# A change to a kernel

A Trainium2 kernel in Tile. Each change is traced through the code before it is run; then its result is given, and at the end why.

## The inputs

From the reference program:

~~~python
D_MODEL = 1024
BATCH = 1
SEQ = 2048
DEPTH = 2
GRID_W = 64
CTX_LEN = 256
N_GROUPS = 4
BRANCH_W = D_MODEL // N_GROUPS
D_MIX = N_GROUPS * BRANCH_W
HEAD_DIM = 64
EPS = 1e-6
ROPE_BASE = 10000.0
GLA_HEADS = BRANCH_W // HEAD_DIM
GLA_DV = HEAD_DIM
GLA_DK = HEAD_DIM // 2
GLA_RANK = 16
GLA_TAU = 16.0
GLA_CHUNK = 64
FNET_GROUPS = 4
FNET_GW = BRANCH_W // FNET_GROUPS
SWA_HEADS = BRANCH_W // HEAD_DIM
SWA_KV_HEADS = 2
SWA_GROUP = SWA_HEADS // SWA_KV_HEADS
SWA_WINDOW = 128
SWA_BLOCK = 128
NA_HEADS = BRANCH_W // HEAD_DIM
NA_KH_MAX = 8
NA_KW = 16
PROJ_WIDTH = (4 * GLA_HEADS * GLA_DK + 2 * GLA_RANK + 2 * BRANCH_W
              + 2 * BRANCH_W
              + 2 * BRANCH_W + 2 * SWA_KV_HEADS * HEAD_DIM
              + 4 * BRANCH_W)
kernel_name = "hybrid_parallel_group_flow_trunk"
_drawn_inputs = setup_inputs
def setup_inputs(seed: int = 0) -> dict:
    key = jax.random.key(seed)
    ks = jax.random.split(key, 20)
    def nrm(k, shape, s):
        return jax.random.normal(k, shape, jnp.float32) * s
    return {
        "x": nrm(ks[0], (BATCH, SEQ, D_MODEL), 1.0),
        "c": nrm(ks[1], (BATCH, D_MODEL), 1.0),
        "ctx": nrm(ks[2], (BATCH, CTX_LEN, D_MODEL), 1.0),
        "c_ctx": nrm(ks[3], (D_MODEL,), 1.0),
        "norm_w": 1.0 + nrm(ks[4], (DEPTH, D_MODEL), 0.02),
        "ada_w": nrm(ks[5], (DEPTH, D_MODEL, 3 * D_MODEL), 0.5 * D_MODEL ** -0.5),
        "ada_b": nrm(ks[6], (DEPTH, 3 * D_MODEL), 0.02),
        "w_in": nrm(ks[7], (DEPTH, D_MODEL, PROJ_WIDTH), D_MODEL ** -0.5),
        "w_out": nrm(ks[8], (DEPTH, D_MIX, D_MODEL), D_MIX ** -0.5),
        "gla_dec_w": nrm(ks[9], (DEPTH, 2, GLA_RANK, GLA_HEADS * GLA_DK), GLA_RANK ** -0.5),
        "gla_dec_b": nrm(ks[10], (DEPTH, 2, GLA_HEADS * GLA_DK), 0.5),
        "gla_out_norm": 1.0 + nrm(ks[11], (DEPTH, GLA_DV), 0.02),
        "fnet_w": nrm(ks[12], (DEPTH, BRANCH_W, BRANCH_W), BRANCH_W ** -0.5),
        "swa_q_norm": 1.0 + nrm(ks[13], (DEPTH, HEAD_DIM), 0.02),
        "swa_k_norm": 1.0 + nrm(ks[14], (DEPTH, HEAD_DIM), 0.02),
        "swa_sink": nrm(ks[15], (DEPTH, SWA_HEADS), 0.5),
        "na_q_norm": 1.0 + nrm(ks[16], (DEPTH, HEAD_DIM), 0.02),
        "na_k_norm": 1.0 + nrm(ks[17], (DEPTH, HEAD_DIM), 0.02),
        "na_rel_bias": nrm(ks[18], (DEPTH, NA_HEADS, 2 * NA_KH_MAX - 1, 2 * NA_KW - 1), 0.1),
    }
def setup_inputs(seed=0):
    import zlib
    import numpy as np
    out = dict(_drawn_inputs(seed))
    spreads = {}
    factors = {'ctx': 3.676,
     'norm_w': 8.0,
     'ada_b': 3.374,
     'gla_out_norm': 8.0,
     'swa_q_norm': 8.0,
     'swa_k_norm': 8.0,
     'swa_sink': 8.0,
     'na_q_norm': 8.0,
     'na_k_norm': 8.0,
     'na_rel_bias': 8.0}
    for name, (base, spread) in spreads.items():
        noise = np.random.default_rng([zlib.crc32(name.encode()), seed]).standard_normal(out[name].shape)
        drawn = base * np.exp(spread * noise) if base else spread * noise
        out[name] = __import__('jax').numpy.asarray(drawn.astype(out[name].dtype))
    for name, factor in factors.items():
        out[name] = (out[name] * factor).astype(out[name].dtype)
    return out
~~~

## The kernel

This version passes the check below. Parts that the changes do not touch are left out, as marked.

~~~python
from contextlib import ExitStack
import numpy as np
import concourse.bass as bass
import concourse.tile as tile
from concourse import mybir
F32 = mybir.dt.float32
F32R = mybir.dt.float32r
U8 = mybir.dt.uint8
I32 = mybir.dt.int32
AF = mybir.ActivationFunctionType
ALU = mybir.AluOpType
PSUM = bass.MemoryType.PSUM
AX = mybir.AxisListType
D = 1024
KB = 8
SUB = 256
NSUB = 9
NT = 18
EPS = 1e-6
NEG = -1e30
RANGE = 70.0
HPB = 3
# ... lines 23 to 28 left out
RG_ROWS = ((0, 12), (4, 20), (12, 28), (20, 32))
CG_COL = (0, 8, 24, 32)
CG_TYPE = (0, 1, 1, 2)
class Kern:
    def __init__(self, nc, tc, a, dbg=None):
        self.nc, self.tc, self.a, self.dbg = nc, tc, a, dbg
        self.mod, self.y, self.sg, self.xsrc, self.xdst, self.nsink = {}, {}, {}, {}, {}, {}
    def scr(self, name, shape):
        if self.dbg is not None and any(name.startswith(d) for d in self.dbg):
            t = self.nc.dram_tensor("dbg_" + name, shape, F32, kind="ExternalOutput").ap()
            return t
        return self.nc.dram_tensor("scr_" + name, shape, F32, kind="Internal").ap()
    def build(self, upto=99):
        nc, tc, a = self.nc, self.tc, self.a
        with ExitStack() as ctx:
            self.const = ctx.enter_context(tc.tile_pool(name="const", bufs=1))
            self.hp = ctx.enter_context(tc.tile_pool(name="hp", bufs=HPB))
            self.wp = ctx.enter_context(tc.tile_pool(name="wp", bufs=2))
            self.xp = ctx.enter_context(tc.tile_pool(name="xp", bufs=2))
            self.ev = ctx.enter_context(tc.tile_pool(name="ev", bufs=2))
            self.sm = ctx.enter_context(tc.tile_pool(name="sm", bufs=4))
            self.pp = ctx.enter_context(tc.tile_pool(name="pp", bufs=2, space=PSUM))
            self.pS = ctx.enter_context(tc.tile_pool(name="pS", bufs=1, space=PSUM))
            self.pm = ctx.enter_context(tc.tile_pool(name="pm", bufs=2, space=PSUM))
            self.py = ctx.enter_context(tc.tile_pool(name="py", bufs=1, space=PSUM))
# ... lines 54 to 56 left out
    def cload(self, name, shape, src, dt=F32):
# ... lines 58 to 78 left out
        def bc(name, n, bufs=1):
# ... lines 80 to 92 left out
    def ada(self, L, parts, pool):
# ... lines 94 to 98 left out
        for part in parts:
            lo, n = (0, 16) if part == 0 else (16, 8)
# ... lines 101 to 125 left out
    def rstd(self, ss, n, scale, tag=""):
# ... lines 127 to 140 left out
    def load_w(self, src):
        nc = self.nc
        lo = self.wp.tile([128, KB, 256], F32R, tag="wlo", name="wlo", bufs=2)
        hi = self.wp.tile([128, KB, 256], F32R, tag="whi", name="whi", bufs=2)
# ... lines 145 to 157 left out
    def prep_h(self, L, s, save):
# ... lines 159 to 161 left out
        st = 1 if s == 0 else 0
        for t in range(2):
# ... lines 164 to 173 left out
            rb = self.sm.tile([128, 128], F32, tag="rb", name="rb", bufs=1)
            nc.vector.tensor_copy(out=rb, in_=rs.to_broadcast([128, 128]))
            nc.tensor.matmul(p1[:, 128:256], rb, self.idn, start=True, stop=True)
            nc.vector.tensor_tensor(out=x, in0=x, in1=p1[:, 128:256].rearrange("p (o c) -> p o c", o=1).to_broadcast([128, KB, 128]), op=ALU.mult)
            for k in range(KB):
                nc.vector.tensor_scalar(out=x[:, k], in0=x[:, k], scalar1=self.mod[L, "am"][:, k, st:st + 1],
                                        scalar2=self.mod[L, "bm"][:, k, st:st + 1], op0=ALU.mult, op1=ALU.add)
            nc.scalar.copy(hh[:, :, c], x)
            nc.vector.tensor_tensor(out=hl[:, :, c], in0=x, in1=hh[:, :, c], op=ALU.subtract)
# ... lines 183 to 185 left out
    def reload_h(self, s):
        nc = self.nc
        hh = self.hp.tile([128, KB, SUB], F32R, tag="hh", name="hh2")
        hl = self.hp.tile([128, KB, SUB], F32R, tag="hl", name="hl2")
        for t in range(2):
            c = slice(t * 128, t * 128 + 128)
            x = self.xp.tile([128, KB, 128], F32, tag="xa", name="x2")
            nc.sync.dma_start(x, self.sh[s][:, :, c])
            nc.scalar.copy(hh[:, :, c], x)
            (nc.gpsimd if t else nc.vector).tensor_tensor(out=hl[:, :, c], in0=x, in1=hh[:, :, c], op=ALU.subtract)
        return hh, hl
    def project(self, L, name, s, h, w):
# ... lines 198 to 200 left out
        if name in ("aqk", "ag", "bg", "cg", "dg"):
            ps = self.pp.tile([128, 2, SUB], F32, tag="p", name="ps")
            for b in range(2):
                c = slice(b * 128, b * 128 + 128)
                self.mm3(ps[:, b], lambda k: wh[:, k, c], lambda k: wl[:, k, c], lambda k: hh[:, k], lambda k: hl[:, k])
            e = self.ev.tile([128, 2, SUB], F32, tag="e", name="ev")
            if name == "aqk":
                nc.scalar.activation(out=e[:, 1], in_=ps[:, 0], func=AF.Copy, scale=32.0 ** -0.5)
                nc.scalar.copy(e[:, 0], ps[:, 1])
                nc.sync.dma_start(self.skq[s], e)
# ... lines 211 to 217 stand in the diff
            for k in range(KB):
                nc.tensor.matmul(ps[0:64, 0:SUB], wh[:, k], hh[:, k], start=(k == 0), stop=False)
                nc.tensor.matmul(ps[0:64, 0:SUB], wh[:, k], hl[:, k], start=False, stop=(k == KB - 1))
            e = self.ev.tile([128, 2, SUB], F32, tag="e", name="ev")
            nc.scalar.copy(e[0:64, 0], ps[0:64, 0:SUB])
# ... lines 223 to 225 left out
        for t in range(2):
            c = slice(t * 128, t * 128 + 128)
            self.mm3(ps[:, t], lambda k: hh[:, k, c], lambda k: hl[:, k, c], lambda k: wh[:, k], lambda k: wl[:, k])
        e = self.ev.tile([128, 2, SUB], F32, tag="e", name="ev")
        if name in ("av", "bv"):
            nc.scalar.copy(e, ps)
# ... lines 232 to 273 stand in the diff
        sq = self.ev.tile([128, 2, n], F32, tag="sq", name="nsq", padded_shape=[128, 2, 256])
        nc.scalar.activation(out=sq, in_=ps, func=AF.Square)
        ss = self.sm.tile([128, 2 * nh], F32, tag=f"ss{nh}", name="ss")
        nc.vector.tensor_reduce(out=ss.rearrange("p (t h) -> p t h", t=2), in_=sq.rearrange("p t (h d) -> p t h d", d=64), op=ALU.add, axis=AX.X)
        rs = self.rstd(ss, 2 * nh, 1.0 / 64)
        nc.vector.tensor_tensor(out=sq, in0=ps, in1=w.rearrange("p (o d) -> p o d", o=1).to_broadcast([128, 2, n]), op=ALU.mult)
        rsb = rs.rearrange("p (t h o) -> p t h o", t=2, o=1).to_broadcast([128, 2, nh, 64])
# ... lines 281 to 285 left out
        rt = self.ev.tile([128, 2, 2, 64], F32, tag="rt", name="rt", bufs=1)
        nc.sync.dma_start(rt, self.a["rope"][s - 1])
        for t in range(2):
            co = rt[:, t, 0].rearrange("p (o d) -> p o d", o=1).to_broadcast([128, nh, 64])
            nc.vector.tensor_tensor(out=e[:, t].rearrange("p (h d) -> p h d", d=64), in0=xn[:, t].rearrange("p (h d) -> p h d", d=64), in1=co, op=ALU.mult)
        sw = self.ev.tile([128, 2, n], F32, tag="sw", name="sw", padded_shape=[128, 2, 256], bufs=1)
        for t in range(2):
            xv = xn[:, t].rearrange("p (h a f d) -> p h a f d", a=2, f=2, d=16)
            sv = sw[:, t].rearrange("p (h a f d) -> p h a f d", a=2, f=2, d=16)
            si = rt[:, t, 1].rearrange("p (a f d) -> p a f d", a=2, f=2)
            for f in range(2):
                sn = si[:, :, f].rearrange("p (o a) d -> p o a d", o=1).to_broadcast([128, nh, 2, 16])
                nc.vector.tensor_tensor(out=sv[:, :, :, f], in0=xv[:, :, :, 1 - f], in1=sn, op=ALU.mult)
        nc.gpsimd.tensor_tensor(out=e, in0=e, in1=sw, op=ALU.add)
    def gla_fast(self, L, s, head, pool):
        nc = self.nc
        full = not (s == 0 and L == 1)
        kq, av, sa = head
        pc = self.pm.tile([128, 2, 2, 128], F32, tag="m", name="pc")
        for t in range(2):
            for d in range(2):
                nc.tensor.matmul(pc[:, d, t], sa[:, t, d * 128:d * 128 + 128], self.ucum[:, d], start=True, stop=True)
# ... lines 308 to 317 left out
        for x, sg, i in ((A, -1.0, 1), (B, 1.0, 0)):
# ... lines 319 to 323 left out
        for t in range(2):
            T = 2 * s + t
# ... lines 326 to 373 left out
    def gla_heads(self, subs, pool, bufs=2):
        nc = self.nc
        sa = pool.tile([128, len(subs), 2, 256], F32, tag="sa", name="sa", bufs=1)
# ... lines 377 to 396 left out
    def gla_slow(self, L, s, pool):
        nc = self.nc
        full = not (s == 0 and L == 1)
        kq, av, sa = self.gla_heads([s], pool, 1)[0]
# ... lines 401 to 443 left out
        for t in range(2):
            T = 2 * s + t
# ... lines 446 to 515 left out
    def gla_guard(self, L):
# ... lines 517 to 526 left out
        ok = nc.values_load(fi[0:1, 0:1], min_val=0, max_val=1)
        with tc.If(ok < 1):
            with tc.tile_pool(name=f"gs{L}", bufs=1) as pool:
# ... lines 530 to 532 left out
    def gla_bwd(self, L, pool):
        nc = self.nc
        sb = None
        won = pool.tile([128, 256], F32, tag="won", name="won", bufs=1)
        nc.sync.dma_start(won, self.a["won"][L].rearrange("(o d) -> o d", o=1).to_broadcast([128, 256]))
        for T in [1, 0] + list(range(17, 1, -1)):
            full = not (T < 2 and L == 1)
            rec = pool.tile([128, 644], F32, tag="brec", name="brec", bufs=3)
            if full:
                nc.sync.dma_start(rec[:, 0:642], self.so[T][:, 0:642])
            else:
                nc.sync.dma_start(rec[:, 256:512], self.so[T][:, 256:512])
                nc.sync.dma_start(rec[:, 640:642], self.so[T][:, 640:642])
            if full:
                o = rec[:, 0:256]
                if sb is not None:
                    po = self.py.tile([128, 512], F32, tag="y", name="pob")
                    sbe = pool.tile([128, 256], F32, tag="sbe", name="sbe", bufs=1)
                    nc.vector.tensor_scalar(out=sbe, in0=sb, scalar1=rec[:, 640:641], scalar2=None, op0=ALU.mult)
# ... lines 552 to 555 left out
                ss = self.sm.tile([128, 4], F32, tag="gss", name="gss")
                nc.vector.tensor_reduce(out=ss, in_=sq.rearrange("p (h d) -> p h d", d=64), op=ALU.add, axis=AX.X)
                rs = self.rstd(ss, 4, 1.0 / 64, "g")
                nc.gpsimd.tensor_tensor(out=o, in0=o, in1=won, op=ALU.mult)
                nc.vector.tensor_tensor(out=sq.rearrange("p (h d) -> p h d", d=64), in0=o.rearrange("p (h d) -> p h d", d=64),
                                        in1=rs.rearrange("p (h o) -> p h o", o=1).to_broadcast([128, 4, 64]), op=ALU.mult)
                pt = self.pm.tile([128, 512], F32, tag="m", name="pyt")
                for b in range(2):
# ... lines 564 to 570 stand in the diff
            else:
                nc.vector.scalar_tensor_tensor(out=s2, in0=sb, scalar=rec[:, 641:642], in1=rec[:, 256:512], op0=ALU.mult, op1=ALU.add)
            sb = s2
    def fnet(self, L, pool, ctx):
# ... lines 575 to 581 left out
        for cb in range(2):
# ... lines 583 to 585 left out
            nc.scalar.copy(G[:, cb], pg)
        XT = pool.tile([128, 2, 2, 9, 128], F32, tag="XT", name="XT", bufs=1)
        for cb in range(2):
            cc = slice(cb * 128, cb * 128 + 128)
            if ctx:
# ... lines 591 to 594 left out
                nc.vector.tensor_tensor(out=w[:, 1], in0=v[:, 0], in1=v[:, 1], op=ALU.subtract)
# ... lines 596 to 598 left out
            for k0 in range(0, nk, 4):
                k1 = min(k0 + 4, nk)
                px = self.pS.tile([128, 4, 2, 128], F32, tag="s", name="px")
                for k2 in range(k0, k1):
                    T = pool.tile([128, 384], F32, tag="T", name="T", bufs=2)
                    if ctx:
                        nc.sync.dma_start(T[:, 0:256], a["tdftc"][k2])
                    else:
                        nc.sync.dma_start(T, a["tdft"][k2])
                    nc.tensor.matmul(px[:, k2 - k0], yr[k2], T[:, 0:256], start=True, stop=(k2 not in yn))
                    if k2 in yn:
                        nc.tensor.matmul(px[:, k2 - k0], yn[k2], T[:, 128:384], start=False, stop=True)
                for i in range(2):
                    (nc.scalar.copy if i else nc.vector.tensor_copy)(out=XT[:, cb, i, k0:k1], in_=px[:, 0:k1 - k0, i])
        groups = [(0, 2)] if ctx else [(0, 4), (4, 8), (8, 9)]
        kk = 2 if ctx else 16
        for ob in range(2):
            oc = slice(ob * 128, ob * 128 + 128)
            yT = pool.tile([128, 2048], F32, tag=("v", "sd")[ob], name="yT", bufs=1)
            yv = yT[:, 0:kk * 128].rearrange("p (a b) -> p b a", b=kk)
            for lo, hi in groups:
                n = (hi - lo) * 128
                pa = []
                p = self.pS.tile([128, 2, 512], F32, tag="s", name="pab")
                for i in range(2):
                    for cb in range(2):
                        nc.tensor.matmul(p[:, i, 0:n], G[:, cb, i, oc], XT[:, cb, i, lo:hi].rearrange("p a b -> p (a b)"), start=(cb == 0), stop=(cb == 1))
                    pa.append(p[:, i, 0:n].rearrange("p (a b) -> p a b", b=128))
                bs = pool.tile([128, 4, 128], F32, tag="bs", name="bs", bufs=2)[:, 0:hi - lo]
                nc.scalar.copy(bs, pa[1])
                nc.vector.tensor_tensor(out=yv[:, lo:hi], in0=pa[0], in1=bs, op=ALU.add)
                if not ctx and lo < 8:
# ... lines 631 to 640 stand in the diff
        v = pool.tile([128, 16, 128], F32, tag="v", name="v", bufs=1)
        for s in range(1, 9):
            nc.sync.dma_start(v[:, 2 * s - 2:2 * s], self.sbv[s][:, :, cc])
        sd = pool.tile([128, 16, 128], F32, tag="sd", name="sd", bufs=1)
# ... lines 645 to 649 left out
        A_, S_ = ALU.add, ALU.subtract
# ... lines 651 to 687 left out
        stt(v3, f[:, 0], c1, u[:, 11], S_)
        tt(o[:, 9], v1, g, A_)
        tt(o[:, 15], v1, g, S_)
        tt(o[:, 11], v3, h, A_)
# ... lines 692 to 728 stand in the diff
        p = self.pS.tile([128, 1024], F32, tag="s", name="pse")
        for lo, hi, k in ((a0, 512, kloc), (512, 768, kc)):
# ... lines 731 to 737 stand in the diff
            so, pi = (x.rearrange("p (a b) -> p a b", a=2) for x in (so, pi))
        nc.vector.tensor_tensor_reduce(out=so, in0=pi, in1=bias, scale=-1.0, scalar=3e38 if nsink is None else nsink,
                                       op0=ALU.add, op1=ALU.min, accum_out=m[:, 0:1])
        w = n
        if nsink is not None:
            nc.gpsimd.tensor_copy(out=S[:, n:n + 1], in_=nsink)
            w = n + 1
        nc.scalar.activation(out=S[:, 0:w], in_=S[:, 0:w], func=AF.Exp, scale=-1.0, bias=m[:, 0:1], accum_out=m[:, 1:2])
        nc.vector.reciprocal(out=m[:, 2:3], in_=m[:, 1:2])
# ... lines 747 to 763 stand in the diff
            if i + early < n and items[i + early][0] is not None:
                items[i + early][0]()
            if 0 <= i < n:
                res[i] = items[i][1]()
            if i >= lead:
                items[i - lead][2](res[i - lead])
    def kv_tiles(self, pool, kt, vt, h0, t0, n):
        kc = pool.tile([128, 2, 256], F32R, tag="kc", name="kc", bufs=2)
        self.load_k(pool, kc, kt, h0, 0, 256)
        kst = None
        if n:
# ... lines 775 to 792 stand in the diff
        hv = half.rearrange("p a (r c) -> p a r c", c=out.shape[-1])
        nc.gpsimd.tensor_tensor(out=out, in0=hv[:, 0], in1=hv[:, 1], op=ALU.add)
    def swa(self, L, pool, jobs):
        nc = self.nc
        st = {}
        sqc, skc, svc = self.sqc, self.skc, self.svc
        lat = [j for j in jobs if j >= 0]
        base, top = max(lat[0] - 1, 0), min(lat[-1] + 1, 15)
        def prep():
            n = top - base + 1
            st["k"] = self.kv_tiles(pool, skc, svc, 0, 256 + 128 * base, 128 * n)
            st["v"] = {}
        def front(j, h):
# ... lines 806 to 816 stand in the diff
            if j < 0:
                return self.attend(pool, qa, qb, h, None, 0, kc[:, g], self.cmask[:, 384:640], ns), vs
            b0, b1 = max(j - 1, 0), min(j + 1, 15)
# ... lines 820 to 823 left out
            S = self.attend(pool, qa, qb, h, kst[:, g, k0:k1], k1 - k0, kc[:, g], bias, ns, j == 15)
            return S, [st["v"][b][:, g] for b in range(b0, b1 + 1)] + vs
        def back(j, h, r):
            if h == 0:
                st["y"] = pool.tile([128, 512], F32, tag="yt", name="yt", bufs=2)
# ... lines 829 to 841 stand in the diff
        def prep(hp):
            st[hp] = self.kv_tiles(pool, skd, svd, 2 * hp, 256 + 64 * r0, 64 * (r1 - r0))
        def front(hp, cg, i):
# ... lines 845 to 857 stand in the diff
                if ("b", i) not in pool_st:
# ... lines 859 to 865 stand in the diff
            if cg == 0 and i == 0:
                st["y"] = pool.tile([128, 512], F32, tag="yt", name="yt", bufs=2)
            yt = st["y"]
# ... lines 869 to 886 stand in the diff
            if i == 0:
                st["y"] = pool.tile([128, 512], F32, tag="yt", name="yt", bufs=2)
# ... lines 889 to 895 stand in the diff
        nc = self.nc
        hh = self.hp.tile([128, KB, SUB], F32R, tag="hh", name="mh")
        hl = self.hp.tile([128, KB, SUB], F32R, tag="hl", name="ml")
        for t in range(2):
# ... lines 900 to 908 stand in the diff
        return hh, hl
    def out_proj(self, L, subs):
        nc, a = self.nc, self.a
# ... lines 912 to 914 left out
        for j, s in self.order(range(4), subs):
# ... lines 916 to 922 left out
            for b in range(2):
                c = slice(b * 128, b * 128 + 128)
# ... lines 925 to 930 left out
    def scratch(self, L):
        a = self.a
        sc = lambda n, shp: [self.scr(f"{n}{L}_{i}", shp) for i in range(NSUB)]
        if L == 0:
            self.xsrc[L] = [a["xin"][s] for s in range(NSUB)]
            self.xdst[L] = sc("x", [128, KB, SUB])
        else:
            self.xsrc[L] = self.xdst[0]
            self.xdst[L] = [None] + [a["out"][s] for s in range(NSUB - 1)]
# ... lines 940 to 952 stand in the diff
            if nm == "lr":
                return self.load_w_lr(self.a["w_lr"][L])
            return self.load_w(self.a["w_in"][L, CHUNKS.index(nm)])
    def chunks(self, L, subs, names, h, ws={}):
        ws = dict(ws)
        for nm, s in self.order(names, subs):
            if nm not in ws:
                ws[nm] = self.chunk_w(L, nm)
            if not (L == 1 and s == 0 and nm in ("cq", "dq", "bv", "ag", "bg", "cg", "dg")):
# ... lines 962 to 968 left out
    def first_chunks(self, L, subs, names, save=True):
# ... lines 970 to 977 left out
    def mix_a(self, L, subs, extra=None):
        with self.tc.tile_pool(name=f"ga{L}_{subs[0]}", bufs=2) as p:
            heads = self.gla_heads(subs, p, 3)
            for s, hd in zip(subs, heads):
# ... lines 982 to 984 left out
    def mix_b(self, L, ctx):
        with self.tc.tile_pool(name=f"fn{L}_{int(ctx)}", bufs=2) as p:
            self.fnet(L, p, ctx)
    def attention(self, L, *phases):
        with self.tc.tile_pool(name=f"at{L}", bufs=2) as p:
            items, self.bias = [], {}
            for ph in phases:
                if ph is None:
                    items += self.na_ctx_rows(L, p)
# ... lines 994 to 1001 left out
    def trunk(self):
        tc = self.tc
        T1, T2, T3 = [0, 1, 2], [3, 4, 5], [6, 7, 8]
        first, kv, gates = ["lr", "av", "aqk"], ["bv", "ckv", "dk", "dv"], ["ag", "bg", "cg", "dg"]
        for L in range(2):
# ... lines 1007 to 1009 left out
            if L == 0:
                with tc.tile_pool(name="ada0", bufs=2) as p, tc.high_priority():
# ... lines 1012 to 1028 left out
            with tc.tile_pool(name=f"gb{L}", bufs=2) as p:
# ... lines 1030 to 1047 left out
def _arrays(i):
# ... lines 1049 to 1053 left out
    A["norm_w"] = _ci(np.asarray(i["norm_w"]).reshape(2, KB, 128).transpose(0, 2, 1))
    A["ada_b"] = _ci(np.asarray(i["ada_b"]).reshape(2, 24, 128).transpose(0, 2, 1))
    A["ada_w"] = _ci(np.asarray(i["ada_w"]).transpose(0, 2, 1).reshape(2, 24, 128, D))
    w = np.asarray(i["w_in"])
    def blk(cols):
        return w[:, :, cols].reshape(2, KB, 128, -1).transpose(0, 2, 1, 3)
    A["w_lr"] = _ci(blk(np.arange(*LR)))
    A["w_in"] = _ci(np.stack([blk(np.arange(*COLS[n])) for n in CHUNKS], 1))
    A["w_out"] = _ci(np.asarray(i["w_out"]).reshape(2, KB, 128, 4, 256).transpose(0, 3, 2, 1, 4))
    dw, db = np.asarray(i["gla_dec_w"]), np.asarray(i["gla_dec_b"])
    dx = np.zeros((2, 65, 256), np.float32)
    for d in range(2):
        for o in (16 * d, 32 + 16 * d):
            dx[:, o:o + 16, 128 * d:128 * d + 128] = dw[:, d]
        dx[:, 64, 128 * d:128 * d + 128] = db[:, d]
    A["decx"] = dx
# ... lines 1070 to 1075 left out
    A["fnet_w"] = _ci(np.asarray(i["fnet_w"]).reshape(2, 2, 128, 256).transpose(0, 2, 1, 3))
# ... lines 1077 to 1079 left out
def _nbias(rb):
    out = np.full((2, 3, 3, 128, 4, 512), NEG, np.float32)
    for rt, rg in enumerate((0, 1, 3)):
        r0, r1 = RG_ROWS[rg]
        for ct, cg in enumerate((0, 1, 3)):
            c0 = CG_COL[cg]
            qr = (8 * rg + np.arange(8))[:, None, None, None]
            qc = (16 * cg + np.arange(16))[None, :, None, None]
            kr = (r0 + np.arange(r1 - r0))[None, None, :, None]
            kc = (c0 + np.arange(32))[None, None, None, :]
            rs, cs = np.clip(qr - 4, 0, 24), np.clip(qc - 8, 0, 48)
            ok = (kr >= rs) & (kr < rs + 8) & (kc >= cs) & (kc < cs + 16)
            dy = np.clip(kr - qr + 7, 0, 14)
# ... lines 1093 to 1100 stand in the diff
    A["idn"] = np.eye(128, dtype=np.float32)
    p = np.arange(128)
    u = np.zeros((128, 2, 128), np.float32)
    u[:, 0][p[:, None] <= p[None, :]] = -1.0 / 16
    u[:, 1][p[:, None] >= p[None, :]] = -1.0 / 16
    A["ucum"] = u
    lm = np.zeros((128, 8, 128), np.float32)
# ... lines 1108 to 1113 left out
    A["bmask"] = (p[:, None] // 32 == np.arange(256)[None, :] // 64).astype(np.float32)
    A["dmul"] = (1 + np.eye(128)).astype(np.float32)
    cm = np.zeros((128, 768), np.float32)
    cm[:, 0:128][p[None, :] < p[:, None]] = NEG
    cm[:, 256:384][p[None, :] > p[:, None]] = NEG
# ... lines 1119 to 1125 left out
    A["cs64"] = cs.astype(np.float32)
    k1 = np.arange(128)
    def dft(L, r, k2s):
        o = []
        for k2 in k2s:
            th = 2 * np.pi * ((p[:, None] * (r * k1[None, :] + k2)) % L) / L
            c, s = np.cos(th) / np.sqrt(L), np.sin(th) / np.sqrt(L)
            o.append(np.concatenate([c, -s, -c], 1))
        return np.stack(o).astype(np.float32)
# ... lines 1135 to 1137 left out
    inv = (10000.0 ** (-np.arange(0, 32, 2, dtype=np.float32) / np.float32(32))).astype(np.float32)
    ang = np.stack([(n // 64)[:, None].astype(np.float32) * inv, (n % 64)[:, None].astype(np.float32) * inv], 1)
    co, si = np.cos(ang), np.sin(ang)
    ct = np.stack([co, co], 2).reshape(2048, 64)
    st = np.stack([-si, si], 2).reshape(2048, 64)
# ... lines 1143 to 1156 left out
~~~

## The check

Each version is built for the chip and then run in the instruction-level simulator with its race detector on. The run must end, and the outputs must be finite and agree with the reference within bounds. A version can fail by a data race, a semaphore race, a deadlock, NaN or inf, wrong values, a read of memory that it has not written, or a refusal by the build. The simulator fills memory that was never written with NaN and refuses most reads of bytes that still belong to an earlier tile. Tile gives a tile its slot at its first write; tiles of one tag take their slots in the order in which the code first writes them, while other ready work may be reordered; a deadlock over slots is found when the kernel is built. The race detector takes semaphore waits and drains, with what follows from them, as order. Queue order serves between TensorE's matmuls and transposes, except in the row-tile case below; on another engine it does not order a compute instruction's write after an earlier compute instruction's read, whatever the distance. It also counts as data races, when nothing orders them, two engines on one PSUM bank and 32-partition quadrant, reads included; two matmuls from different row tiles of one tiling mode into one bank and quadrant; and two Pool instructions in which different Q7 cores both read or both write the same 16 partitions, the cores being counted from each operand's start partition. A wait on an engine's compute instruction covers its earlier compute instructions. Most reads of SBUF or PSUM bytes last written under another tensor's name are refused, padding included.

## Change 1, to the kernel above

~~~diff
--- before.py
+++ after.py
@@ -211,7 +211,7 @@
             else:
                 nc.scalar.activation(out=e, in_=ps, func=AF.Tanh, scale=0.5)
                 nc.vector.scalar_tensor_tensor(out=e, in0=e, scalar=1.0, in1=ps, op0=ALU.add, op1=ALU.mult)
-                nc.sync.dma_start(self.sg[L]["abcd".index(name[0])][s], e)
+                nc.sync.dma_start(self.sg[L][s][:, 2 * "abcd".index(name[0]):][:, 0:2], e)
             return
         if name == "lr":
             ps = self.pp.tile([128, 512], F32, tag="p", name="plr")
@@ -232,42 +232,62 @@
             nc.sync.dma_start((self.sav if name == "av" else self.sbv)[s], e)
         elif name == "dv":
             nc.scalar.copy(e, ps)
-            nc.sync.dma_start(self.svd[s * SUB:s * SUB + SUB].rearrange("(t p) d -> p t d", p=128), e)
+            dst = self.svd[s * SUB:s * SUB + SUB]
+            if s == 0:
+                nc.sync.dma_start(dst.rearrange("(t p) d -> p t d", p=128), e)
+            else:
+                for t in range(2):
+                    nc.sync.dma_start(dst.rearrange("(c r) d -> r c d", r=4)[2 * t:2 * t + 2], e[:, t])
         elif name == "ckv":
             nc.scalar.copy(e[:, :, 128:256], ps[:, :, 128:256])
             nc.sync.dma_start(self.svc[s * SUB:s * SUB + SUB].rearrange("(t p) d -> p t d", p=128), e[:, :, 128:256])
             self.normrope(ps[:, :, 0:128], e[:, :, 0:128], 2, self.wck, s)
-            self.split_t(e, 1, self.skc, s)
+            self.split_t(e, "ckv", s)
         else:
             w = {"cq": self.wcq, "dq": self.wdq, "dk": self.wdk}[name]
             self.normrope(ps, e, 4, w, s if name == "cq" else None)
-            self.split_t(e, 2, {"cq": self.sqc, "dq": self.sqd, "dk": self.skd}[name], s, name == "dq" and s > 0)
-    def split_t(self, e, n, dst, s, grid=False):
-        nc = self.nc
+            self.split_t(e, name, s)
+    def split_t(self, e, name, s):
+        nc = self.nc
+        n = 1 if name == "ckv" else 2
         p = self.ph.tile([128, 2, 256], F32, tag="h", name="pst")
         for i in range(n):
             for t in range(2):
                 nc.tensor.transpose(p[:, i, t * 128:t * 128 + 128], e[:, t, i * 128:i * 128 + 128], self.idn)
         hi = self.ev.tile([128, 2, 256], F32R, tag="sq", name="th")
         lo = self.ev.tile([128, 2, 256], F32R, tag="e", name="tl")
-        if grid:
-            hv, lv = (x.rearrange("p i (g r c) -> p i r g c", g=4, r=4) for x in (hi, lo))
-            pv = p.rearrange("p i (r g c) -> p i r g c", g=4, r=4)
+        tok = slice(s * SUB, s * SUB + SUB)
+        if s > 0 and name in ("dq", "dk"):
+            if name == "dq":
+                hv, lv = (x.rearrange("p i (g r c) -> p i r g c", g=4, r=4) for x in (hi, lo))
+                pv = p.rearrange("p i (r g c) -> p i r g c", g=4, r=4)
+            else:
+                hv, lv = (x.rearrange("p i (c r) -> p i r c", r=4) for x in (hi, lo))
+                pv = p.rearrange("p i (r c) -> p i r c", r=4)
             for i in range(n):
                 nc.scalar.copy(hv[:, i], pv[:, i])
                 nc.vector.tensor_tensor(out=lv[:, i], in0=pv[:, i], in1=hv[:, i], op=ALU.subtract)
         else:
             nc.scalar.copy(hi[:, 0:n], p[:, 0:n])
             nc.vector.tensor_tensor(out=lo[:, 0:n], in0=p[:, 0:n], in1=hi[:, 0:n], op=ALU.subtract)
-        for d, x in zip(range(2), (hi, lo)):
+        for l, x in zip(range(2), (hi, lo)):
             x = x.bitcast(F32)
-            if grid:
-                g = self.sqd_grid[d]
-                for i in range(n):
-                    half = ((s - 1) % 2) * 64
-                    nc.sync.dma_start(g[i * 128:i * 128 + 128, (s - 1) // 2, :, half:half + 64], x[:, i].rearrange("p (g c) -> p g c", g=4))
-            else:
-                nc.sync.dma_start(dst[d].rearrange("(i p) t -> p i t", p=128)[:, :, s * SUB:s * SUB + SUB], x[:, 0:n])
+            if name == "cq":
+                nc.sync.dma_start(self.sqc[l].rearrange("(i p) t -> p i t", p=128)[:, :, tok], x)
+            elif name == "ckv":
+                nc.sync.dma_start(self.skc[:, l, :, tok], x[:, 0])
+            elif name == "dk":
+                for i in range(2):
+                    nc.sync.dma_start(self.skd[2 * i:2 * i + 2, l, :, tok], x[:, i])
+            else:
+                for i in range(2):
+                    for h in range(2):
+                        v = x[64 * h:64 * h + 64, i]
+                        if s == 0:
+                            nc.sync.dma_start(self.sqx[:, i, :, h, l].rearrange("t d c -> d t c"), v.rearrange("d (t c) -> d t c", t=2))
+                        else:
+                            half = ((s - 1) % 2) * 64
+                            nc.sync.dma_start(self.sqd[(s - 1) // 2, i, :, :, h, l, half:half + 64].rearrange("g d c -> d g c"), v.rearrange("d (g c) -> d g c", g=4))
     def normrope(self, ps, e, nh, w, s):
         nc = self.nc
         n = nh * 64
@@ -564,7 +584,7 @@
                     nc.tensor.transpose(pt[:, b * 128:b * 128 + 128], sq[:, b * 128:b * 128 + 128], self.idn)
                 y = pool.tile([128, 2, 128], F32, tag="by", name="by", bufs=1)
                 nc.scalar.copy(y, pt[:, 0:256].rearrange("p (b c) -> p b c", b=2))
-                nc.sync.dma_start(self.y[L][0][T // 2][:, :, (T % 2) * 128:(T % 2) * 128 + 128], y)
+                nc.sync.dma_start(self.y[L][T // 2][:, 0:2, (T % 2) * 128:(T % 2) * 128 + 128], y)
             s2 = pool.tile([128, 256], F32, tag="sbk", name="sbk", bufs=2)
             if sb is None:
                 nc.vector.tensor_copy(out=s2, in_=rec[:, 256:512])
@@ -631,10 +651,10 @@
                     m0 = max(lo, 1)
                     nc.vector.tensor_tensor(out=yv[:, 16 - m0:16 - hi:-1, ::-1], in0=pa[0][:, m0 - lo:], in1=bs[:, m0 - lo:], op=ALU.subtract)
             if ctx:
-                nc.sync.dma_start(self.y[L][1][0][:, ob], yT[:, 0:256])
+                nc.sync.dma_start(self.y[L][0][:, 2 + ob], yT[:, 0:256])
             else:
                 for s in range(1, 9):
-                    nc.sync.dma_start(self.y[L][1][s][:, ob], yT[:, (s - 1) * 256:s * 256])
+                    nc.sync.dma_start(self.y[L][s][:, 2 + ob], yT[:, (s - 1) * 256:s * 256])
     def fft16(self, pool, cc):
         nc = self.nc
         c1, s1, c2 = float(np.cos(np.pi / 8)), float(np.sin(np.pi / 8)), float(np.sqrt(0.5))
@@ -692,37 +712,35 @@
         tt(o[:, 13], v3, h, S_)
         return {k: o[:, k] for k in range(9)}, {k: o[:, 8 + k] for k in range(1, 8)}
     def load_k(self, pool, dst, src, h0, t0, n):
+        src = src[h0:h0 + 2].rearrange("h l d t -> (l d) h t")
         for c in range(0, n, 256):
             w = min(256, n - c)
             st = pool.tile([128, 2, 256], F32, tag="ks", name="ks", bufs=2)
-            for d in range(2):
-                v = src[d].rearrange("(h d) t -> d h t", d=64)[:, h0:h0 + 2, t0 + c:t0 + c + w]
-                self.nc.sync.dma_start(st[64 * d:64 * d + 64, :, 0:w], v)
+            self.nc.sync.dma_start(st[:, :, 0:w], src[:, :, t0 + c:t0 + c + w])
             self.nc.scalar.copy(dst[:, :, c:c + w], st[:, :, 0:w])
-    def load_q(self, pool, src, n):
-        if n == 2:
-            q = pool.tile([128, 2, 2, 128], F32R, tag="q", name="q", bufs=3)
-            st = pool.tile([128, 2, 2, 128], F32, tag="ks", name="qs", bufs=2)
-            parts = [(q, st, [st[:, 0], st[:, 1]])]
-            qa, qb = q[:, 0], q[:, 1]
-        else:
-            qa, qb = (pool.tile([128, 4, 128], F32R, tag="q", name="q", bufs=3) for _ in range(2))
-            sa, sb = (pool.tile([128, 4, 128], F32, tag="ks", name="qs", bufs=2) for _ in range(2))
-            parts = [(qa, sa, [sa]), (qb, sb, [sb])]
-        d = 0
-        for q, st, ss in parts:
-            for x in ss:
-                for o in range(2):
-                    self.nc.sync.dma_start(x[64 * o:64 * o + 64], src(d))
-                d += 1
+    def load_q(self, pool, src):
+        q = pool.tile([128, 2, 2, 128], F32R, tag="q", name="q", bufs=3)
+        st = pool.tile([128, 2, 2, 128], F32, tag="ks", name="qs", bufs=2)
+        self.nc.sync.dma_start(st, src.rearrange("d h l t -> d (h l t)").rearrange("(o d) x -> o d x", o=1).to_broadcast([2, 64, 512]))
+        self.nc.scalar.copy(q, st)
+        return q[:, :, 0], q[:, :, 1]
+    def load_q4(self, pool, src):
+        out = []
+        for d in range(2):
+            q = pool.tile([128, 4, 128], F32R, tag="q", name="q", bufs=3)
+            st = pool.tile([128, 4, 128], F32, tag="ks", name="qs", bufs=2)
+            for o in range(2):
+                self.nc.sync.dma_start(st[64 * o:64 * o + 64], src(d))
             self.nc.scalar.copy(q, st)
-        return qa, qb
-    def load_v(self, pool, dst, src):
-        nc = self.nc
-        v = pool.tile([128, 2, 64], F32, tag="vr", name="vr", bufs=3)
-        nc.sync.dma_start(v.rearrange("p h d -> p (h d)"), src)
-        nc.scalar.copy(dst[:, :, 0:64], v)
-        nc.gpsimd.tensor_tensor(out=dst[:, :, 64:128], in0=v, in1=dst[:, :, 0:64], op=ALU.subtract)
+            out.append(q)
+        return out
+    def load_v(self, pool, dst, src, n):
+        nc = self.nc
+        v = pool.tile([128, 4, 128], F32, tag="vr", name="vr", bufs=2)[:, 0:n]
+        nc.sync.dma_start(v, src)
+        v = v.rearrange("p n (h d) -> p n h d", h=2)
+        nc.scalar.copy(dst[:, 0:n, :, 0:64], v)
+        nc.gpsimd.tensor_tensor(out=dst[:, 0:n, :, 64:128], in0=v, in1=dst[:, 0:n, :, 0:64], op=ALU.subtract)
     def attend(self, pool, qa, qb, h, kloc, nloc, kc, bias, nsink=None, split=False):
         nc = self.nc
         n, a0 = nloc + 256, 512 - nloc
@@ -731,7 +749,7 @@
             if hi > lo:
                 nc.tensor.matmul(p[:, lo:hi], qa[:, h], k, start=True, stop=False)
                 nc.tensor.matmul(p[:, lo:hi], qb[:, h], k, start=False, stop=True)
-        S = pool.tile([128, 772], F32, tag="S", name="S", bufs=4)
+        S = pool.tile([128, 772], F32, tag="S", name="S", bufs=3)
         m = self.sm.tile([128, 4], F32, tag="am", name="am", bufs=6)
         so, pi = S[:, 0:n], p[:, a0:768]
         if split:
@@ -747,17 +765,20 @@
         dg = pool.tile([128, 128], F32, tag="dg", name="dg", bufs=3)
         nc.gpsimd.tensor_tensor(out=dg, in0=self.idn, in1=m[:, 2:3].to_broadcast([128, 128]), op=ALU.mult)
         return S, dg
-    def pt_split(self, S, dg, n, hi, lo):
-        nc = self.nc
-        c0 = 0
-        for w in ((4, 2) if n == 6 else (3, 2) if n == 5 else (n,)):
+    def pt_split(self, pool, S, dg, n):
+        nc = self.nc
+        out = []
+        for c0 in range(0, n, 3):
+            w = min(3, n - c0)
             p = self.pm.tile([128, 4, 128], F32, tag="m", name="ppt")
+            pt = pool.tile([128, 3, 2, 128], F32R, tag="pt", name="pt", bufs=3)
             for i in range(w):
                 nc.tensor.matmul(p[:, i], S[:, (c0 + i) * 128:(c0 + i + 1) * 128], dg, start=True, stop=True)
-            nc.scalar.copy(hi(c0, c0 + w), p[:, 0:w])
-            nc.vector.tensor_tensor(out=lo(c0, c0 + w), in0=p[:, 0:w], in1=hi(c0, c0 + w), op=ALU.subtract)
-            c0 += w
-    def pipeline(self, items, lead=3, early=5):
+            nc.scalar.copy(pt[:, 0:w, 0], p[:, 0:w])
+            nc.vector.tensor_tensor(out=pt[:, 0:w, 1], in0=p[:, 0:w], in1=pt[:, 0:w, 0], op=ALU.subtract)
+            out += [pt[:, i] for i in range(w)]
+        return out
+    def pipeline(self, items, lead=2, early=5):
         n = len(items)
         res = [None] * n
         for i in range(-early, n + lead):
@@ -775,18 +796,16 @@
             kst = pool.tile([128, 2, 1024], F32R, tag="kst", name="kst", bufs=2)
             self.load_k(pool, kst, kt, h0, t0, n)
         vc = pool.tile([128, 2, 2, 128], F32R, tag="vc", name="vc", bufs=1)
-        for c in range(2):
-            self.load_v(pool, vc[:, c], vt[c * 128:c * 128 + 128, h0 * 64:h0 * 64 + 128])
+        self.load_v(pool, vc, vt[0:256, h0 * 64:h0 * 64 + 128].rearrange("(n p) d -> p n d", p=128), 2)
         return kc, vc, kst
     def head_out(self, pool, st, i, S, vs, out):
         nc = self.nc
         if i == 0:
             st["py"] = self.py.tile([128, 2, 2, 128], F32, tag="y", name="py")
         py = st["py"][:, i]
-        pt = pool.tile([128, 6, 2, 128], F32R, tag="pt", name="pt", bufs=2)
-        self.pt_split(*S, len(vs), lambda a, b: pt[:, a:b, 0], lambda a, b: pt[:, a:b, 1])
+        pt = self.pt_split(pool, *S, len(vs))
         for c, v in enumerate(vs):
-            nc.tensor.matmul(py, v, pt[:, c], start=(c == 0), stop=(c == len(vs) - 1))
+            nc.tensor.matmul(py, v, pt[c], start=(c == 0), stop=(c == len(vs) - 1))
         half = pool.tile([64, 2, 128], F32, tag="half", name="half", bufs=1)
         nc.scalar.copy(half, py[64:128])
         nc.vector.tensor_tensor(out=half, in0=py[0:64], in1=half, op=ALU.add)
@@ -806,11 +825,14 @@
             g = h // 2
             kc, vc, kst = st["k"]
             if h == 0:
-                st[j] = self.load_q(pool, lambda d: sqc[d].rearrange("(h d) t -> d h t", d=64)[:, :, (j + 2) * 128:(j + 3) * 128], 4)
+                st[j] = self.load_q4(pool, lambda d: sqc[d].rearrange("(h d) t -> d h t", d=64)[:, :, (j + 2) * 128:(j + 3) * 128])
                 for b in range(max(j - 1, 0), min(j + 1, 15) + 1 if j >= 0 else 0):
                     if b not in st["v"]:
-                        v = st["v"][b] = pool.tile([128, 2, 128], F32R, tag="vd", name="vd", bufs=10)
-                        self.load_v(pool, v, svc[256 + 128 * b:384 + 128 * b])
+                        n = min(top - b + 1, 4)
+                        v = pool.tile([128, 4, 2, 128], F32R, tag="vd", name="vd", bufs=3)
+                        self.load_v(pool, v, svc[256 + 128 * b:256 + 128 * (b + n)].rearrange("(n p) d -> p n d", p=128), n)
+                        for x in range(n):
+                            st["v"][b + x] = v[:, x]
             qa, qb = st[j]
             ns = self.nsink[L][:, h:h + 1]
             vs = [vc[:, c, g] for c in range(2)]
@@ -829,13 +851,13 @@
             yt = st["y"].rearrange("p (a b) -> p a b", a=4)
             self.head_out(pool, st, h % 2, *r, yt[64 * (h % 2):64 * (h % 2) + 64, h // 2:h // 2 + 1])
             if h == 3:
-                nc.sync.dma_start(self.y[L][2][(j + 2) // 2][:, :, (j % 2) * 128:(j % 2) * 128 + 128], yt[:, 0:2])
+                nc.sync.dma_start(self.y[L][(j + 2) // 2][:, 4:6, (j % 2) * 128:(j % 2) * 128 + 128], yt[:, 0:2])
         return [(prep if j == jobs[0] and h == 0 else None, lambda j=j, h=h: front(j, h), lambda r, j=j, h=h: back(j, h, r))
                 for j in jobs for h in range(4)]
     def na(self, L, pool, rg):
         nc = self.nc
         st, pool_st = {}, self.bias
-        skd, svd, grid = self.skd, self.svd, self.sqd_grid
+        skd, svd, sqd = self.skd, self.svd, self.sqd
         r0, r1 = RG_ROWS[rg]
         ng = (r1 - r0) // 4
         nloc, a0 = ng * 128, 512 - ng * 128
@@ -845,13 +867,11 @@
             c0 = CG_COL[cg]
             kc, vc, kst = st[hp]
             if i == 0:
-                st["q"] = self.load_q(pool, lambda d: grid[d].rearrange("(h d) a b c -> d h a b c", d=64)[:, 2 * hp:2 * hp + 2, rg, cg], 2)
-                vs = []
-                for n in range(ng):
-                    vd = pool.tile([128, 2, 128], F32R, tag="vd", name="vd", bufs=10)
-                    src = svd[256 + (r0 + 4 * n) * 64:256 + (r0 + 4 * n + 4) * 64].rearrange("(r c) d -> r c d", c=64)
-                    self.load_v(pool, vd, src[:, c0:c0 + 32, 128 * hp:128 * hp + 128])
-                    vs.append(vd)
+                st["q"] = self.load_q(pool, sqd[rg, hp, cg])
+                vd = pool.tile([128, 4, 2, 128], F32R, tag="vd", name="vd", bufs=3)
+                src = svd[256 + 64 * r0:256 + 64 * r1].rearrange("(n q) d -> q n d", q=256)
+                self.load_v(pool, vd, src[4 * c0:4 * c0 + 128, :, 128 * hp:128 * hp + 128], ng)
+                vs = [vd[:, n] for n in range(ng)]
                 st["v"] = vs
             vs, (qa, qb) = st["v"], st["q"]
             if cg != 2:
@@ -859,7 +879,7 @@
                     b = pool_st["b", i] = pool.tile([128, 768], F32, name=f"bias{i}", bufs=1)
                     nc.gpsimd.memset(b[:, 512:768], 0.0)
                 nc.sync.dma_start(pool_st["b", i][:, a0:512], self.a["nbias"][L, (0, 1, 1, 2)[rg], CG_TYPE[cg]][:, 2 * hp + i, 0:nloc])
-            kv = kst[:, i].rearrange("p (r c) -> p r c", c=64)[:, 0:r1 - r0, c0:c0 + 32]
+            kv = kst[:, i].rearrange("p (n q) -> p n q", q=256)[:, 0:ng, 4 * c0:4 * c0 + 128]
             S = self.attend(pool, qa, qb, i, kv, nloc, kc[:, i], pool_st["b", i][:, a0:768])
             return S, [v[:, i] for v in vs] + [vc[:, c, i] for c in range(2)]
         def back(hp, cg, i, r):
@@ -869,18 +889,18 @@
             self.head_out(pool, st, i, *r, yt[64 * i:64 * i + 64].rearrange("p (r c) -> p r c", c=64)[:, :, 16 * cg:16 * cg + 16])
             if cg == 3 and i == 1:
                 for n in range(2):
-                    nc.sync.dma_start(self.y[L][3][2 * rg + n + 1][:, hp], yt[:, n * 256:n * 256 + 256])
+                    nc.sync.dma_start(self.y[L][2 * rg + n + 1][:, 6 + hp], yt[:, n * 256:n * 256 + 256])
         return [((lambda a=a: prep(a[0])) if a[1:] == (0, 0) else None, lambda a=a: front(*a), lambda r, a=a: back(*a, r))
                 for a in ((hp, cg, i) for hp in range(2) for cg in range(4) for i in range(2))]
     def na_ctx_rows(self, L, pool):
         nc = self.nc
         st = {}
-        sqd, skd, svd = self.sqd, self.skd, self.svd
+        sqx, skd, svd = self.sqx, self.skd, self.svd
         def prep(hp):
             st[hp] = self.kv_tiles(pool, skd, svd, 2 * hp, 0, 0)
         def front(hp, t, i):
             if i == 0:
-                st["q"] = self.load_q(pool, lambda d: sqd[d].rearrange("(h d) t -> d h t", d=64)[:, 2 * hp:2 * hp + 2, t * 128:t * 128 + 128], 2)
+                st["q"] = self.load_q(pool, sqx[t, hp])
             kc, vc, _ = st[hp]
             return self.attend(pool, *st["q"], i, None, 0, kc[:, i], self.cmask[:, 384:640]), [vc[:, c, i] for c in range(2)]
         def back(hp, t, i, r):
@@ -889,7 +909,7 @@
             yt = st["y"]
             self.head_out(pool, st, i, *r, yt[64 * i:64 * i + 64, 0:128].rearrange("p (r c) -> p r c", c=128))
             if i == 1:
-                nc.sync.dma_start(self.y[L][3][0][:, hp, t * 128:t * 128 + 128], yt[:, 0:128])
+                nc.sync.dma_start(self.y[L][0][:, 6 + hp, t * 128:t * 128 + 128], yt[:, 0:128])
         return [((lambda a=a: prep(a[0])) if a[1:] == (0, 0) else None, lambda a=a: front(*a), lambda r, a=a: back(*a, r))
                 for a in ((hp, t, i) for hp in range(2) for t in range(2) for i in range(2))]
     def prep_mix(self, L, s):
@@ -900,9 +920,8 @@
             c = slice(t * 128, t * 128 + 128)
             g = self.xp.tile([128, KB, 128], F32, tag="xa", name="g")
             y = self.xp.tile([128, KB, 128], F32, tag="xb", name="y", bufs=1)
-            for m in range(4):
-                nc.sync.dma_start(g[:, 2 * m:2 * m + 2], self.sg[L][m][s][:, :, c])
-                nc.sync.dma_start(y[:, 2 * m:2 * m + 2], self.y[L][m][s][:, :, c])
+            nc.sync.dma_start(g, self.sg[L][s][:, :, c])
+            nc.sync.dma_start(y, self.y[L][s][:, :, c])
             nc.vector.tensor_tensor(out=y, in0=y, in1=g, op=ALU.mult)
             nc.scalar.copy(hh[:, :, c], y)
             (nc.gpsimd if t else nc.vector).tensor_tensor(out=hl[:, :, c], in0=y, in1=hh[:, :, c], op=ALU.subtract)
@@ -940,13 +959,12 @@
         self.sh = sc("h", [128, KB, SUB])
         self.skq, self.sbv, self.sav = (sc(n, [128, 2, SUB]) for n in ("kq", "bv", "av"))
         self.slr = sc("lr", [64, SUB])
-        self.sqc, self.skd = (self.scr(f"{n}{L}", [2, 256, NT * 128]) for n in ("qc", "kd"))
-        self.skc, self.sqd = self.scr(f"kc{L}", [2, 128, NT * 128]), self.scr(f"qd{L}", [2, 256, SUB])
-        self.sqd_grid = self.scr(f"qg{L}", [2, 256, 4, 4, 128])
+        self.sqc = self.scr(f"qc{L}", [2, 256, NT * 128])
+        self.skc, self.skd = self.scr(f"kc{L}", [2, 2, 64, NT * 128]), self.scr(f"kd{L}", [4, 2, 64, NT * 128])
+        self.sqx, self.sqd = self.scr(f"qx{L}", [2, 2, 64, 2, 2, 128]), self.scr(f"qd{L}", [4, 2, 4, 64, 2, 2, 128])
         self.svc, self.svd = self.scr(f"vc{L}", [NT * 128, 128]), self.scr(f"vd{L}", [NT * 128, 256])
         self.so = [self.scr(f"so{L}_{i}", [128, 644]) for i in range(NT)]
-        self.sg[L] = [sc(f"g{m}", [128, 2, SUB]) for m in range(4)]
-        self.y[L] = [sc(f"y{m}", [128, 2, SUB]) for m in range(4)]
+        self.sg[L], self.y[L] = sc("g", [128, KB, SUB]), sc("y", [128, KB, SUB])
         self.sf = None
     def chunk_w(self, L, nm):
         with self.tc.high_priority():
@@ -1093,8 +1111,9 @@
             dx = np.clip(kc - qc, -15, 15) + 15
             ok, dy, dx = np.broadcast_arrays(ok, dy, dx)
             n = (r1 - r0) * 32
-            g = rb[:, :, dy, dx].reshape(2, 4, 128, n).transpose(0, 2, 1, 3)
-            out[:, rt, ct, :, :, :n] = np.where(ok.reshape(128, 1, n), g, np.float32(NEG))
+            g = rb[:, :, dy, dx].transpose(0, 2, 3, 1, 4, 5)
+            g = np.where(ok[None, :, :, None], g, np.float32(NEG)).reshape(2, 128, 4, -1, 4, 32)
+            out[:, rt, ct, :, :, :n] = g.transpose(0, 1, 2, 3, 5, 4).reshape(2, 128, 4, n)
     return out
 def _consts():
     A = {}
~~~

### Trace

**Step 1. Hunks, in order.**
- project: gates go to `self.sg[L][s]`, two blocks of eight. For s > 0, `dv` stores tokens of a 256 block as (c r).
- split_t: picks by name. dk is column-major within a block, and there are new DRAM layouts `skc`, `skd`, `sqx`, `sqd`.
- gla_bwd, fnet, swa, na, na_ctx_rows: y goes to `self.y[L][s]` at blocks 0:2, 2+ob, 4:6, 6+hp.
- load_k: one DMA over (l d). load_q: one broadcast DMA. load_q4: the old four-head form. load_v: n blocks at once, `vr` 3 to 2 slots.
- attend: `S` 4 to 3 slots. pt_split: groups of three, `pt` 3 slots. pipeline: lead 3 to 2.
- swa and na: `vd` of four blocks, 3 slots. na: `kv` and v indexed by q = 4c + r.
- prep_mix: whole-tile loads. scratch: new shapes. _nbias: key order changed.

**Step 2. Gates and y.** Does each block of the merged tensors get written before prep_mix? `"abcd".index` gives 0 to 3, so gates fill 0:2, 2:4, 4:6, 6:8. The y writes are `[:, 0:2]` (gla), `2 + ob` (fnet, ob 0 and 1), `4:6` (swa) and `6 + hp` (na). For s = 0 the writers are T = 0, 1, fnet with ctx, j = -2, -1 through `(j + 2) // 2` = 0, and na_ctx_rows with t = 0, 1. All eight blocks and 256 columns are covered, the same set that the four old tensors needed. Names `g0_3` and `y0_3` collide with nothing printed.

**Step 3. dk order.** Is the permutation right? p holds token r*64 + c. `pv` is "(r c) -> r c" and `hv` is "(c r) -> r c", so token (r, c) lands at column 4c + r. The store `skd[2 * i:2 * i + 2, l, :, tok]` is [2, 64, 256] against x[:, i] [128, 256]: partition 64h + d goes to head 2i + h, row d. The leading-dim split resembles the passing load of [r, 32, 128] into a [128, 128] view, and the SBUF side keeps its partitions in dim 0, as the Trainium skill's DMA page demands. For s = 0 the order stays plain, as the context needs.

**Step 4. dv order.** e[:, t] has partition p = 64r' + c, with r = 2t + r'. The destination `"(c r) d -> r c d"` sliced at `2 * t:2 * t + 2` puts it at 4c + r. This matches K.

**Step 5. Reads in na.** r0 is 0, 4, 12 or 20, all multiples of 4, so 256 + 64*r0 is the start of a block. ng is 3, 4, 4, 3. For cg = 0, q runs 0 to 127, thus c 0 to 31. For cg = 3, c0 = 32 and q runs 128 to 255, inside the block. `kv` takes `0:ng` of `kst`; the unwritten tail for ng = 3 is not read. The v source `[4 * c0:4 * c0 + 128, :, ...]` has the same order, and its shape [128, ng, 128] equals that of the tile slice.

**Step 6. Bias.** rb[:, :, dy, dx] is (2, 4, 8, 16, R, 32), and transposed (2, 8, 16, 4, R, 32). The mask `ok[None, :, :, None]` is (1, 8, 16, 1, R, 32). Reshaped to (2, 128, 4, R/4, 4, 32) and swapped in the last two dims, the flat index is n*128 + 4c + r. K, V and bias agree, so softmax and sum are unchanged apart from key order.

**Step 7. Queries.** For s > 0, (g, d, half) is written to `sqd[(s-1)//2, i, :, :, h, l, half:half+64]`; s = 1 and s = 2 fill both halves of rg 0. Within a half the order is r*16 + c, as the output view `c=16` wants. For s = 0, `sqx[:, i, :, h, l]` becomes d t c. load_q reads [64, h, l, 128] flat as 512, repeated for two partition halves, into `st`; `q[:, :, 0]` is the high part and `q[:, :, 1]` the low. With `k` as (l d), qa gives qhi*(khi + klo) and qb gives the low terms, as before. Does the DMA accept [128, 2, 2, 128] against [2, 64, 512]? Both hold 65536 elements and `st` is contiguous per partition. The passing code already pairs unequal ranks, though never with unequal trailing dims. The Trainium skill does not say what the builder checks here; a residual risk stays.

**Step 8. load_k.** `src[h0:h0 + 2].rearrange("h l d t -> (l d) h t")`: the l stride is 64 d strides, so the group is regular. Partition 64l + d equals the old `64 * d` placement. `skc` has two heads with h0 = 0; `skd` has four with h0 = 0 or 2.

**Step 9. swa values.** Say base = 0, top = 15. j = 0 finds b = 0 missing, n = 4, blocks 0 to 3. j = 3 meets b = 4 and loads 4 to 7. j = 11 meets 12 and takes the slot of 0 to 3, whose last reader is j = 4, whose back part is long emitted. At the end n = min(top - b + 1, 4) stops at top, and `kst` already reads to top. Two `vd` tiles are live at most, of three. In na, front of item 4 comes after back of items 0 and 1, so again two are live.

**Step 10. Slots of S, dg, pt.** With lead 2, front(i) writes S before back(i - 2): three are live in three slots. `dg` has three, also enough. `m` has six. head_out takes two `pt` tiles for n = 4 (3 + 1), n = 5 (3 + 2) and n = 6 (3 + 3), one for n = 2, all from three slots; the PE reads of one item precede the next item's second write in code. `pt[c]` is [128, 2, 128], the shape of `py`.

**Step 11. vr with two slots.** Can early prep block it? `vc` has one slot, so the prep at a - 5 keeps one `vr` until back(a - 1). Formerly each prep took two of three; now it takes one of two, leaving one for vd loads. With context rows, hp = 1 is prepared at step a - 1, so both slots can be held. The next load then waits for back(a - 1), whose inputs, S, dg and an older vd, are already loaded; nothing in that chain waits on the new `vr`. No cycle forms. The `ks` uses per load_q and load_k chunk stay one at a time.

**Step 12. Engines and space.** Pool reads `v` and `dst`, both SBUF, with three free dims. PSUM tile "m" stays one bank, and writer and readers are tracked. In bytes per partition: vd 10240 to 12288, vr 1536 to 4096, S down 3104, pt 12288 to 9216. The net is a decrease of about 1.5 KB.

**Step 13. Left-out users.** Unprinted lines might still index `self.sg` or `self.y` the old way; the printed users are all converted.

**Step 14. Weighing.** No order, layout or slot fault was found. The riskiest new access is the reordered K/V/bias triple in na, closed by `g.transpose(0, 1, 2, 3, 5, 4)` agreeing with `"p i (c r) -> p i r c"` and `"(c r) d -> r c d"`. Next is the load_q shape pairing, where a build refusal is the likeliest failure. The forecast is a pass.

Verdict before the run: it passes the check (chance of passing: 84 in 100).

### Result

The version passed the check.

## Why change 1 passed

A near version deadlocked:

~~~text
DeadlockException: Deadlock detected!
Tile vr_11050 (needed by I-11051, InstDMACopy from kernel.py::740) is waiting for a slot of tag 'vr' (without tag= or offset=, a tile's tag is its name) of pool 'at0' (bufs=1); all of that tag's slots are held by vr_11004.
Tile vc_11003 (needed by I-11006, InstTensorCopy from kernel.py::742) is waiting for a slot of tag 'vc' (without tag= or offset=, a tile's tag is its name) of pool 'at0' (bufs=1); all of that tag's slots are held by vc_10923.
[cut]
~~~

From that version to this one:

~~~diff
--- before.py
+++ after.py
@@ -737,5 +737,5 @@
     def load_v(self, pool, dst, src, n):
         nc = self.nc
-        v = pool.tile([128, 4, 128], F32, tag="vr", name="vr", bufs=1)[:, 0:n]
+        v = pool.tile([128, 4, 128], F32, tag="vr", name="vr", bufs=2)[:, 0:n]
         nc.sync.dma_start(v, src)
         v = v.rearrange("p n (h d) -> p n h d", h=2)
@@ -750,5 +750,5 @@
                 nc.tensor.matmul(p[:, lo:hi], qa[:, h], k, start=True, stop=False)
                 nc.tensor.matmul(p[:, lo:hi], qb[:, h], k, start=False, stop=True)
-        S = pool.tile([128, 772], F32, tag="S", name="S", bufs=4)
+        S = pool.tile([128, 772], F32, tag="S", name="S", bufs=3)
         m = self.sm.tile([128, 4], F32, tag="am", name="am", bufs=6)
         so, pi = S[:, 0:n], p[:, a0:768]
@@ -779,5 +779,5 @@
             out += [pt[:, i] for i in range(w)]
         return out
-    def pipeline(self, items, lead=3, early=5):
+    def pipeline(self, items, lead=2, early=5):
         n = len(items)
         res = [None] * n
~~~

The riskiest place is the `vr` staging tile of an early `prep`. `early=5` emits `load_v` for the next `vc` while the old `vc` is still needed, and `vc` has `bufs=1`. That copy waits for the old group's last `head_out`. In `na`, fronts still to come in the old group call `load_v` for `vd`, and each needs a `vr` slot. With `bufs=2` the blocked prep holds one slot and the `vd` loads use the other, so the old group finishes and frees `vc`.

The near version has `bufs=1`. Its message gives both waits: `vr_11050` waits for the slot held by `vr_11004`, and `vc_11003` waits for the slot held by `vc_10923`. Likely `vr_11004` is the staging tile of `vc_11003`, and `vr_11050` that of a `vd` load which the last readers of `vc_10923` need. That closes the cycle.

The other two edits keep a balance: `lead=3` goes with four `S`, `lead=2` with three. Neither removes that cycle by itself (not run). The deciding rule is the message's: a tile waits for a slot of its tag until a holder releases it. The order comes from the code. The parent kernel had three `vr` slots, of which a prep used two.

On a chip. No chip run of this version is shown, and a pass in the simulator leaves that open.

The trace in hindsight. Step 11 decided it: it asked whether early prep can block `vr`, counted one slot held until back(a - 1) and one left for `vd` loads, and the near version's message names that very wait. Recounted: `vr` 1536 to 4096, `vd` 10240 to 12288, `S` down 3104 (3088 padded to a multiple of 32), `pt` 12288 to 9216, net 1568 bytes less; three `S` for lead 2 is right. The pass settles step 7's doubt whether the build accepts [128, 2, 2, 128] against [2, 64, 512], and step 13's doubt about unprinted users of `self.sg` and `self.y`. Step 9 assumed base 0 and top 15; the job lists are left out.

To carry over. When a change merges loads through a shared staging tag and a prefetch fills that tag ahead of a destination with one slot, count the staging slots the blocked prefetch holds and check that one remains for the loads the destination's current readers still need.
